# GLA unit in the gated-linear-attention phase rewritten: batched chunk-pair states, 64×64 score blocks, plain fp32 matmuls in place of hi/lo splits

A Trainium2 kernel in Tile, reviewed for correctness before it was run.

## The reference

~~~python
import math
import jax, jax.numpy as jnp
from jax import lax
import numpy as np
D_MODEL = 1024
BATCH = 1
SEQ = 2048
DEPTH = 1
CHUNK = 64
D_MIX = D_MODEL
D_ATT = D_MIX // 2
N_ATT_HEADS = 8
ATT_HEAD_DIM = D_ATT // N_ATT_HEADS
LEFT_CHUNKS = 8
BAND = (LEFT_CHUNKS + 1) * CHUNK
REL_CLIP = 128
D_GLA_V = D_MIX - D_ATT
N_GLA_HEADS = 4
D_GLA_K = D_GLA_V // 2
GLA_HEAD_K = D_GLA_K // N_GLA_HEADS
GLA_HEAD_V = D_GLA_V // N_GLA_HEADS
GLA_LOW_RANK = 16
GLA_TAU = 16.0
D_PLE = 256
LN_EPS = 1e-5
RMS_EPS = 1e-6
DEEPNORM_ALPHA = (2.0 * DEPTH) ** 0.25
DEEPNORM_BETA = (8.0 * DEPTH) ** -0.25
D_IN_PROJ = 4 * D_ATT + 2 * D_GLA_K + 2 * D_GLA_V + GLA_LOW_RANK
kernel_name = "hymba_chunked_attn_gla_deepnorm"
def _split_sizes():
    return (D_ATT, D_ATT, D_ATT, D_ATT, D_GLA_K, D_GLA_K, D_GLA_V, D_GLA_V, GLA_LOW_RANK)
def layer_norm(x, g, b):
    xf = x.astype(jnp.float32)
    mu = jnp.mean(xf, axis=-1, keepdims=True)
    xc = xf - mu
    var = jnp.mean(xc * xc, axis=-1, keepdims=True)
    y = xc * lax.rsqrt(var + LN_EPS) * g.astype(jnp.float32) + b.astype(jnp.float32)
    return y.astype(x.dtype)
def chunk_band_attention(q, k, v, rel_table):
    b, s, h, dh = q.shape
    nc = s // CHUNK
    q = jnp.transpose(q, (0, 2, 1, 3))
    k = jnp.transpose(k, (0, 2, 1, 3))
    v = jnp.transpose(v, (0, 2, 1, 3))
    left = LEFT_CHUNKS * CHUNK
    k_pad = jnp.pad(k, ((0, 0), (0, 0), (left, 0), (0, 0)))
    v_pad = jnp.pad(v, ((0, 0), (0, 0), (left, 0), (0, 0)))
    q_chunks = jnp.moveaxis(q.reshape(b, h, nc, CHUNK, dh), 2, 0)
    qi = jnp.arange(CHUNK)[:, None]
    kj = jnp.arange(BAND)[None, :]
    rel = qi + left - kj
    rel_idx = jnp.clip(rel, -REL_CLIP, REL_CLIP) + REL_CLIP
    bias = rel_table.astype(jnp.float32)[:, rel_idx]
    scale = ATT_HEAD_DIM ** -0.5
    def one_chunk(args):
        c, q_blk = args
        start = c * CHUNK
        k_blk = lax.dynamic_slice_in_dim(k_pad, start, BAND, axis=2)
        v_blk = lax.dynamic_slice_in_dim(v_pad, start, BAND, axis=2)
        sc = jnp.einsum('bhqd,bhkd->bhqk', q_blk, k_blk).astype(jnp.float32) * scale + bias
        valid = (start - left + kj) >= 0
        sc = jnp.where(valid, sc, -1e30)
        pr = jax.nn.softmax(sc, axis=-1)
        return jnp.einsum('bhqk,bhkd->bhqd', pr.astype(v_blk.dtype), v_blk)
    out = lax.map(one_chunk, (jnp.arange(nc), q_chunks))
    out = jnp.transpose(out, (1, 0, 3, 2, 4))
    return out.reshape(b, s, h * dh)
def gla_chunked(q, k, v, log_a):
    b, s, h, dk = q.shape
    dv = v.shape[-1]
    nc = s // CHUNK
    f32 = jnp.float32
    qf = q.astype(f32).reshape(b, nc, CHUNK, h, dk) * (dk ** -0.5)
    kf = k.astype(f32).reshape(b, nc, CHUNK, h, dk)
    vf = v.astype(f32).reshape(b, nc, CHUNK, h, dv)
    L = jnp.cumsum(log_a.astype(f32).reshape(b, nc, CHUNK, h, dk), axis=2)
    L_end = L[:, :, -1:]
    eL = jnp.exp(L)
    e_negL = jnp.exp(-L)
    q_fwd = qf * eL
    a_causal = jnp.einsum('bnthd,bnshd->bnhts', q_fwd, kf * e_negL)
    a_anti = jnp.einsum('bnthd,bnshd->bnhts', qf * e_negL, kf * eL)
    tril = jnp.tril(jnp.ones((CHUNK, CHUNK), dtype=bool))
    att = jnp.where(tril, a_causal, a_anti)
    o_intra = jnp.einsum('bnhts,bnshv->bnthv', att, vf)
    kv = jnp.einsum('bnshd,bnshv->bnhdv', kf * jnp.exp(L_end - L), vf)
    chunk_decay = jnp.exp(L_end[:, :, 0])
    def step(state, inp):
        dec, kv_c = inp
        return dec[..., None] * state + kv_c, state
    init = jnp.zeros((b, h, dk, dv), f32)
    _, s_prev = lax.scan(step, init, (jnp.moveaxis(chunk_decay, 1, 0), jnp.moveaxis(kv, 1, 0)))
    s_prev = jnp.moveaxis(s_prev, 0, 1)
    o_inter = jnp.einsum('bnthd,bnhdv->bnthv', q_fwd, s_prev)
    return (o_intra + o_inter).reshape(b, s, h, dv)
def setup_inputs(seed: int = 0) -> dict:
    key = jax.random.key(seed)
    ks = jax.random.split(key, 20)
    f32 = jnp.float32
    n = jax.random.normal
    x = n(ks[0], (BATCH, SEQ, D_MODEL), f32)
    p = n(ks[1], (DEPTH, BATCH, SEQ, D_PLE), f32)
    ln_in_g = 1.0 + 0.02 * n(ks[2], (D_MODEL,), f32)
    ln_in_b = 0.02 * n(ks[3], (D_MODEL,), f32)
    w_in = n(ks[4], (DEPTH, D_MODEL, D_IN_PROJ), f32) * D_MODEL ** -0.5
    w_gla_gate = n(ks[5], (DEPTH, GLA_LOW_RANK, D_GLA_K), f32) * GLA_LOW_RANK ** -0.5
    b_gla_gate = 0.1 * n(ks[6], (DEPTH, D_GLA_K), f32) + 1.0
    rel_bias = 0.1 * n(ks[7], (DEPTH, N_ATT_HEADS, 2 * REL_CLIP + 1), f32)
    gla_norm_g = 1.0 + 0.02 * n(ks[8], (DEPTH, N_GLA_HEADS, GLA_HEAD_V), f32)
    w_out = n(ks[9], (DEPTH, D_MIX, D_MODEL), f32) * (D_MIX ** -0.5) * DEEPNORM_BETA
    w_ple = n(ks[10], (DEPTH, D_PLE, D_MODEL), f32) * D_PLE ** -0.5
    w_ple_gate = n(ks[11], (DEPTH, D_MODEL, D_MODEL), f32) * D_MODEL ** -0.5
    b_ple_gate = 0.02 * n(ks[12], (DEPTH, D_MODEL), f32)
    ln_g = 1.0 + 0.02 * n(ks[13], (DEPTH, D_MODEL), f32)
    ln_b = 0.02 * n(ks[14], (DEPTH, D_MODEL), f32)
    return {"x": x, "p": p, "ln_in_g": ln_in_g, "ln_in_b": ln_in_b, "w_in": w_in,
            "w_gla_gate": w_gla_gate, "b_gla_gate": b_gla_gate, "rel_bias": rel_bias,
            "gla_norm_g": gla_norm_g, "w_out": w_out, "w_ple": w_ple,
            "w_ple_gate": w_ple_gate, "b_ple_gate": b_ple_gate, "ln_g": ln_g, "ln_b": ln_b}
def reference(x, p, ln_in_g, ln_in_b, w_in, w_gla_gate, b_gla_gate, rel_bias,
              gla_norm_g, w_out, w_ple, w_ple_gate, b_ple_gate, ln_g, ln_b):
    b, s, _ = x.shape
    split_points = np.cumsum(np.array(_split_sizes()))[:-1].tolist()
    h = layer_norm(x, ln_in_g, ln_in_b)
    for i in range(DEPTH):
        proj = h @ w_in[i]
        (aq, ak, av, ag, gq, gk, gv, gg, glr) = jnp.split(proj, split_points, axis=-1)
        att = chunk_band_attention(
            aq.reshape(b, s, N_ATT_HEADS, ATT_HEAD_DIM),
            ak.reshape(b, s, N_ATT_HEADS, ATT_HEAD_DIM),
            av.reshape(b, s, N_ATT_HEADS, ATT_HEAD_DIM),
            rel_bias[i])
        att = att * jax.nn.silu(ag)
        gate_logit = (glr @ w_gla_gate[i] + b_gla_gate[i]).astype(jnp.float32)
        log_a = jax.nn.log_sigmoid(gate_logit) / GLA_TAU
        o = gla_chunked(
            gq.reshape(b, s, N_GLA_HEADS, GLA_HEAD_K),
            gk.reshape(b, s, N_GLA_HEADS, GLA_HEAD_K),
            gv.reshape(b, s, N_GLA_HEADS, GLA_HEAD_V),
            log_a.reshape(b, s, N_GLA_HEADS, GLA_HEAD_K))
        o = o * lax.rsqrt(jnp.mean(o * o, axis=-1, keepdims=True) + RMS_EPS) \
            * gla_norm_g[i].astype(jnp.float32)
        gla = o.reshape(b, s, D_GLA_V).astype(h.dtype) * jax.nn.silu(gg)
        mix = jnp.concatenate([att.astype(h.dtype), gla], axis=-1) @ w_out[i]
        r = DEEPNORM_ALPHA * h + mix
        ple_gate = jax.nn.sigmoid(r @ w_ple_gate[i] + b_ple_gate[i])
        r = r + ple_gate * (p[i] @ w_ple[i])
        h = layer_norm(r, ln_g[i], ln_b[i])
    return h
_first_inputs = setup_inputs
def setup_inputs(seed=0):
    import zlib
    import numpy as np
    out = dict(_first_inputs(seed))
    spreads = {}
    factors = {'ln_in_g': 2.803,
     'ln_in_b': 2.977,
     'w_gla_gate': 3.024,
     'b_gla_gate': 6.109,
     'rel_bias': 8.0,
     'gla_norm_g': 8.0,
     'b_ple_gate': 8.0,
     'ln_g': 2.74,
     'ln_b': 2.873}
    for name, (base, spread) in spreads.items():
        noise = np.random.default_rng([zlib.crc32(name.encode()), seed]).standard_normal(out[name].shape)
        drawn = base * np.exp(spread * noise) if base else spread * noise
        out[name] = __import__('jax').numpy.asarray(drawn.astype(out[name].dtype))
    for name, factor in factors.items():
        out[name] = (out[name] * factor).astype(out[name].dtype)
    return out
_narrow_inputs = setup_inputs
def setup_inputs(seed=0):
    out = dict(_narrow_inputs(seed))
    wider = {'gla_norm_g': 3.91, 'b_ple_gate': 12.0, 'ln_g': 3.09, 'ln_b': 3.08}
    for name, times in wider.items():
        mean = out[name].mean()
        out[name] = (mean + times * (out[name] - mean)).astype(out[name].dtype)
    return out
_drawn_inputs = setup_inputs
def setup_inputs(seed=0):
    import zlib
    import numpy as np
    out = dict(_drawn_inputs(seed))
    spreads = {}
    factors = {'b_ple_gate': 2.668}
    for name, (base, spread) in spreads.items():
        noise = np.random.default_rng([zlib.crc32(name.encode()), seed]).standard_normal(out[name].shape)
        drawn = base * np.exp(spread * noise) if base else spread * noise
        out[name] = __import__('jax').numpy.asarray(drawn.astype(out[name].dtype))
    for name, factor in factors.items():
        out[name] = (out[name] * factor).astype(out[name].dtype)
    return out
~~~

## The kernel before

This version passed the check below.

Parts that the change does not touch are left out, as marked.

~~~python
import heapq
from contextlib import ExitStack
import numpy as np
import concourse.bacc as bacc
import concourse.bass as bass
import concourse.tile as tile
from concourse import mybir
from concourse._compat import with_exitstack
from concourse.bass_utils import run_bass_kernel_spmd
import concourse._compat as _compat
def _quiet(msg, *args, **kwargs):
    kwargs.pop("level", None)
_compat.warn_once_per_call_stack = _quiet
_compat.log.warn_once_per_call_stack = _quiet
try:
    bass.log.warn_once_per_call_stack = _quiet
except Exception:
    pass
F32 = mybir.dt.float32
F32R = mybir.dt.float32r
I32 = mybir.dt.int32
AF = mybir.ActivationFunctionType
OP = mybir.AluOpType
AX = mybir.AxisListType
NEG = -1e30
ALPHA = 2.0 ** 0.25
NU = 61
DELAY = 1
LN_EPS = 1e-5
RMS_EPS = 1e-6
TAU_INV = 1.0 / 16.0
QSCALE = 0.125
# ... lines 33 to 48 left out
):
    nc = tc.nc
    seq = x.shape[0]
    NSB = seq // 1024
    base = ctx.enter_context(tc.tile_pool(name="base", bufs=1))
    pool_w = ctx.enter_context(tc.tile_pool(name="pool_w", bufs=8))
    pool_r = ctx.enter_context(tc.tile_pool(name="pool_r", bufs=2))
    pool_u = ctx.enter_context(tc.tile_pool(name="pool_u", bufs=NU))
    pool_p = ctx.enter_context(tc.tile_pool(name="pool_p", bufs=5))
    pool_t = ctx.enter_context(tc.tile_pool(name="pool_t", bufs=4))
    small = ctx.enter_context(tc.tile_pool(name="small", bufs=4))
    dram = ctx.enter_context(tc.tile_pool(name="dram", bufs=1, space=bass.MemoryType.DRAM))
    pproj = ctx.enter_context(tc.tile_pool(name="pproj", bufs=2, space=bass.MemoryType.PSUM))
    ptp = ctx.enter_context(tc.tile_pool(name="ptp", bufs=1, space=bass.MemoryType.PSUM))
    def U(name, dt=F32):
        return pool_u.tile([128, 512], dt, name=name, tag="u")
# ... lines 65 to 71 left out
    def run_pend(limit, heap=pend):
        while heap and heap[0][0] <= limit:
            heapq.heappop(heap)[2]()
    def step(sd):
        try:
            w = next(sd["gen"])
# ... lines 78 to 83 left out
    def tick():
# ... lines 85 to 87 left out
        for sd in list(sides):
            while not sd["over"] and sd["due"] <= clock["t"]:
                step(sd)
    def set_side(gen, scale=1.0, delay=0.0, limit=None, carry=False):
        sides.append({"gen": gen, "scale": scale, "due": clock["t"] + 1 + delay, "done": 0,
                      "limit": limit, "over": False, "carry": carry})
    def end_sides(every=False):
        for sd in list(sides):
            while not sd["over"] and (every or not sd["carry"]):
# ... lines 97 to 103 left out
    ident = base.tile([128, 128], F32, name="ident")
    anti = base.tile([128, 128], F32, name="anti")
# ... lines 106 to 110 left out
    vecs = base.tile([128, 30], F32, name="vecs")
# ... lines 112 to 114 left out
    hbpg = base.tile([128, 8], F32, name="hbpg")
    nc.vector.tensor_scalar(hbpg, vecs[:, 16:24], 0.5, None, op0=OP.mult)
    nhalf = base.tile([128, 8], F32, name="nhalf")
    nc.vector.memset(nhalf, -0.5)
    state = [[base.tile([128, 128], F32, name=f"st{s}_{i}") for i in range(2)] for s in range(2)]
    for s in range(2):
        nc.vector.memset(state[s][0], 0.0)
    wgt = base.tile([128, 256], F32R, name="wgt")
    def copy_split(src, hi, lo, lo_eng):
        nc.vector.tensor_copy(hi, src)
        lo_eng.tensor_tensor(lo, src, hi.bitcast(F32), op=OP.subtract)
    def rstd_of(var, eps, n):
        v1 = small.tile([128, 4], F32, name="v1")
        nc.vector.tensor_scalar(v1[:, :n], var, eps, None, op0=OP.add)
        r = small.tile([128, 4], F32, name="rstd")
# ... lines 130 to 139 left out
    def pair_stat(sts):
        mv = small.tile([128, 2, 2], F32, name="bmv2")
# ... lines 142 to 144 left out
    def pair_nm(mv, r, n=2):
        nm = small.tile([128, 2], F32, name="nmr2")
        nc.vector.scalar_tensor_tensor(nm[:, :n], mv[:, :n, 0], -1.0, r[:, :n], op0=OP.mult, op1=OP.mult)
        return nm
    def x_stat(xs, blocks):
        sts = []
        for b in blocks:
            st = small.tile([128, 2, 6], F32, name="bst")
# ... lines 153 to 165 left out
    def x_norm(xs, on_act=False):
        for b in range(4):
            st = small.tile([128, 2, 6], F32, name="bst")
            for i, h in enumerate(xs[b]):
                nc.vector.bn_stats(st[:, i, :], h)
            mv = small.tile([128, 2], F32, name="bmv")
# ... lines 172 to 174 left out
            if on_act:
                nm = small.tile([128, 1], F32, name="nmr")
# ... lines 177 to 206 left out
    def w_tile(pool, dt, i, name, tag="w"):
        return pool.tile([128, 1088], dt, name=name, tag=tag)[:, 0:w_cols(i)].rearrange(
# ... lines 209 to 222 left out
    def w_keep(i):
        if keys.count(keys[i]) > 1:
            kept[keys[i]] = d = dram.tile([2, 128, w_cols(i)], F32, name="wkept%d" % i)
# ... lines 226 to 252 left out
    def gemm(i, ks, c0, rhs, evac, last, cols=slice(0, 512), ps=None, lo_last=False):
        w_split(i)
        hi, lo = wt[i]
        if ps is None:
            ps = pproj.tile([128, 512], F32, name="proj")
# ... lines 258 to 274 left out
    AQ, AK, AV, AG, GQ, GK, GV, GG = 0, 4, 8, 12, 16, 18, 20, 24
# ... lines 276 to 278 left out
    I = lambda *ns: [("i", n) for n in ns]
# ... lines 280 to 295 left out
    def load_rows():
        rows = []
        for i in range(2):
            for hf in range(2):
                t = pool_p.tile([128, 640], F32, name="rows", tag="p")
# ... lines 301 to 305 left out
    def ln_store(sb, g, b, hf, y, rows, eng, mul=None):
        (mul or nc.vector).tensor_tensor(y, y, rows[hf], op=OP.mult)
        eng.tensor_tensor(y, y, rows[2 + hf], op=OP.add)
        ln_put(sb, g, b, hf, y)
    def ln_put(sb, g, b, hf, y):
        t0 = sb * 1024 + g * 512 + b * 128
        nc.sync.dma_start(out[t0:t0 + 128, hf * 512:(hf + 1) * 512], y)
    def ln_out(sb, g, rows, ys, pst):
        for b in range(4):
            st = small.tile([128, 2, 6], F32, name="bst")
            pss = []
            for hf in range(2):
                ps = pst()
                for k in range(4):
                    nc.tensor.transpose(ps[:, k * 128:(k + 1) * 128],
                                        ys[hf * 4 + k][:, b * 128:(b + 1) * 128], ident)
                nc.vector.bn_stats(st[:, hf, :], ps)
                pss.append(ps)
                yield
            mv = small.tile([128, 2], F32, name="bmv")
            nc.vector.bn_aggr(mv, st)
            nm = small.tile([128, 1], F32, name="nmu")
# ... lines 328 to 334 left out
            for hf in range(2):
                nc.vector.scalar_tensor_tensor(y[hf], y[hf], r[:, 0:1], rows[hf],
                                               op0=OP.mult, op1=OP.mult)
                nc.gpsimd.tensor_tensor(y[hf], y[hf], rows[2 + hf], op=OP.add)
                ln_put(sb, g, b, hf, y[hf])
            yield
    def ln_last(sb, g, rows, ys, pst):
        st = [small.tile([128, 8, 6], F32, name="bst8") for _ in range(4)]
        y = [[U("ysb"), U("ysb")] for _ in range(4)]
        pss = {}
        def part(b, ks, ps):
            c = lambda k: slice(k % 4 * 128, k % 4 * 128 + 128)
            for k in ks:
                nc.tensor.transpose(ps[:, c(k)], ys[k][:, b * 128:(b + 1) * 128], ident)
            for k in ks:
                nc.vector.bn_stats(st[b][:, k, :], ps[:, c(k)])
# ... lines 351 to 362 left out
        for b in range(4):
            ps = pst(0)
            part(b, range(4), ps)
            nc.scalar.activation(y[b][0], ps, AF.Copy)
            yield 3
        yield 2
# ... lines 369 to 377 left out
        yield 3
        fin(0, 1, nc.gpsimd)
        fin(0, 0, nc.gpsimd)
        yield 1
        for b in range(2, 4):
            pss[b] = pst(b - 2)
            part(b, range(4, 6), pss[b])
        fin(1, 0, nc.gpsimd, nc.gpsimd)
        yield 3.5
        norm(1, 1)
        yield 100
        TT = lambda eng, b, hf, i, op: eng.tensor_tensor(y[b][hf], y[b][hf], rows[2 * i + hf], op=op)
# ... lines 390 to 395 left out
        for b in range(2):
            nc.vector.scalar_tensor_tensor(y[2 + b][1], pss[2 + b], mv[:, b, 0:1], rows[1],
                                           op0=OP.subtract, op1=OP.mult)
        nm = pair_nm(mv, r)
        TT(nc.gpsimd, 1, 1, 1, OP.add)
        ln_put(sb, g, 1, 1, y[1][1])
        for b in (1, 0):
            nc.scalar.activation(y[2 + b][0], y[2 + b][0], AF.Identity, bias=nm[:, b:b + 1], scale=r[:, b:b + 1])
        for b in range(2):
            nc.vector.scalar_tensor_tensor(y[2 + b][1], y[2 + b][1], r[:, b:b + 1], rows[3],
                                           op0=OP.mult, op1=OP.add)
            ln_put(sb, g, 2 + b, 1, y[2 + b][1])
        TT(nc.gpsimd, 3, 0, 0, OP.mult)
        TT(nc.vector, 2, 0, 0, OP.mult)
        TT(nc.vector, 2, 0, 1, OP.add)
        ln_put(sb, g, 2, 0, y[2][0])
        TT(nc.vector, 3, 0, 1, OP.add)
        ln_put(sb, g, 3, 0, y[3][0])
    def silu_evac(ps, k, g, first):
        t = U("t")
        nc.scalar.activation(t, ps, AF.Tanh, scale=0.5)
        if first:
            mix[k][g] = U("mix")
            nc.vector.scalar_tensor_tensor(mix[k][g], t, 1.0, ps, op0=OP.add, op1=OP.mult)
        else:
            nc.vector.scalar_tensor_tensor(t, t, 1.0, ps, op0=OP.add, op1=OP.mult)
            nc.vector.scalar_tensor_tensor(mix[k][g], t, 0.5, mix[k][g], op0=OP.mult, op1=OP.mult)
    Fd = dram.tile([8, 64, 768], F32, name="relrows")
    khist = dram.tile([4, 2, 128, 512], F32, name="khist")
    vhist = dram.tile([2, 4, 2, 2, 128, 512], F32, name="vhist")
    def rel_load():
        ext = pool_t.tile([128, 6, 256], F32, name="ext", tag="t").rearrange("p a b -> p (a b)")[0:8, 0:768]
        nc.sync.dma_start(ext[:, 511:767], relr[:, 0:256])
        return ext
    def rel_rows(ext):
        nc.vector.memset(ext[:, 767:768], 0.0)
        nc.vector.tensor_copy(ext[:, 0:511], ext[:, 511:512].to_broadcast([8, 511]))
        nc.scalar.dma_start(Fd, ext[:, None, :].to_broadcast([8, 64, 768]))
    def gla_phase(sb):
        es = ExitStack()
        gps = es.enter_context(tc.tile_pool(name="glaps", bufs=1, space=bass.MemoryType.PSUM))
        glrT = [U("glrT", F32R), U("glrT", F32R)]
        for t in glrT:
            nc.gpsimd.memset(t.bitcast(F32), 0.0)
        antib = anti.bitcast(I32)[:, None, :].to_broadcast([128, 2, 128])
        att = []
        ps_tp = lambda: ptp.tile([128, 512], F32, name="tp")
        ps_kv = lambda: gps.tile([128, 512], F32, name="kvp")
        ins = {}
        def ev_q(u):
            def ev(ps):
                ins[u, "q"] = U("gq")
                nc.scalar.activation(ins[u, "q"], ps, AF.Copy, scale=QSCALE)
            return ev
        def ev_k(u):
            def ev(ps):
                ins[u, "k"] = U("gk")
                nc.scalar.activation(ins[u, "k"], ps, AF.Copy)
            return ev
        def gemm_v(i, u, b0, lo_last=False, last=False):
# ... lines 456 to 459 left out
            W = [wt[i + n] if nw > 256 else [t.rearrange("p (k a) c -> p k (a c)", a=2) for t in wt[i + n]]
# ... lines 461 to 466 left out
            for b in (b0, b0 + 1):
                if nw > 256 or b == b0:
                    ps = pproj.tile([128, 512], F32, name="proj")
# ... lines 470 to 473 left out
                job = sum(job, [])
                for n, (k, h, m) in enumerate(job):
                    nc.tensor.matmul(ps[:, c0:c0 + nw], lhsT=h[k][g][:, b * 128:(b + 1) * 128],
                                     rhs=W[k // 4][m][:, k % 4, :], start=(n == 0), stop=(n == 23))
                    j += 1
# ... lines 479 to 485 left out
            if nw == 256:
                v = ins[u, "v"][b0 // 2].rearrange("p b c -> p (b c)")
                defer(1, lambda: nc.scalar.activation(v, ps, AF.Copy))
        def ev_vg(ps, u, b):
            v, gl = ins[u, "v"][b // 2][:, b % 2, :], ins[u, "g"]
            nc.scalar.activation(v, ps[:, 0:256], AF.Copy)
            nc.scalar.activation(gl[:, b * 16:b * 16 + 16], ps[:, 256:272], AF.Copy)
            if b == 3:
                defer(3, lambda: ev_g(u % 2, gl))
        def ev_g(g, gl):
            p2 = ps_tp()
            for b in range(4):
                nc.tensor.transpose(p2[0:16, b * 128:(b + 1) * 128], gl[:, b * 16:b * 16 + 16], ident)
            hl = glrT[g]
            nc.scalar.activation(hl[0:16, :], p2[0:16, :], AF.Copy)
            nc.scalar.activation(hl[64:80, :], p2[0:16, :], AF.Copy)
            nc.vector.tensor_tensor(hl[32:48, :], p2[0:16, :], hl[0:16, :].bitcast(F32), op=OP.subtract)
        def state_split(s, i):
            copy_split(state[s][i], *sd[i], nc.vector)
        half = [slice(0, 64), slice(64, 128)]
        gated = {}
        def gates(s, g):
            eL, en, L, kd = (U(n) for n in ("eL", "en", "L", "kd"))
            z = ps_tp()
            nc.tensor.matmul(z, lhsT=wgt[:, s * 128:(s + 1) * 128], rhs=glrT[g], start=True, stop=True)
            bg = bgate[:, s:s + 1]
            yield 1
            nc.scalar.activation(eL, z, AF.Abs, bias=bg)
            nc.scalar.activation(eL, eL, AF.Exp, scale=-1.0)
            nc.vector.tensor_scalar(en, z, bg, 0.0, op0=OP.add, op1=OP.min)
            yield 2
            nc.scalar.activation(eL, eL, AF.Ln, bias=1.0)
            yield 2.2
            nc.vector.tensor_tensor(en, en, eL, op=OP.subtract)
            nc.vector.tensor_tensor_scan(L, mask, en, 0.0, OP.mult, OP.add)
            yield 1.5
            nc.scalar.activation(eL, L, AF.Exp, scale=TAU_INV)
            nc.scalar.activation(en, L, AF.Exp, scale=-TAU_INV)
            Le = c42(L)[:, :, :, 63]
            W = small.tile([128, 4, 2], F32, name="W")
            nc.vector.tensor_tensor(W[:, :, 0], Le[:, :, 0], Le[:, :, 1], op=OP.add)
            nc.vector.tensor_copy(W[:, :, 1], Le[:, :, 1])
            dA = small.tile([128, 4, 2], F32, name="dA")
            yield 1.2
            kn = pool_t.tile([128, 6, 256], F32, name="kn", tag="t").rearrange(
                "p a b -> p (a b)")[:, 0:768].rearrange("p (b a t) -> p b a t", b=4, a=3)
            nc.vector.tensor_tensor(c42(kd), W[:, :, :, None].to_broadcast([128, 4, 2, 64]), c42(L),
                                    op=OP.subtract)
            nc.vector.tensor_tensor(kn[:, :, 1, :], Le[:, :, 0:1].to_broadcast([128, 4, 64]),
                                    c42(L)[:, :, 0, :], op=OP.subtract)
            nc.scalar.activation(dA[:, :, 0], W[:, :, 0], AF.Exp, scale=TAU_INV)
            nc.scalar.activation(dA[:, :, 1], Le[:, :, 0], AF.Exp, scale=TAU_INV)
            yield 1.5
            nc.scalar.activation(kd, kd, AF.Exp, scale=TAU_INV)
            nc.scalar.activation(kn[:, :, 1, :], kn[:, :, 1, :], AF.Exp, scale=TAU_INV)
            gated[s, g] = eL, en, kd, kn, dA
        def c42(t):
            return t.rearrange("p (b c t) -> p b c t", c=2, t=64)
        def unit(s, g, before):
            yield from before
            u = 2 * s + g
            q, k = ins.pop((u, "q")), ins.pop((u, "k"))
            v = ins.pop((u, "v"))
            eL, en, kd, kn, dA = gated.pop((s, g))
            qf, kf, qp = (U(n) for n in ("qf", "kf", "qp"))
            qn = pool_t.tile([128, 6, 256], F32, name="qn", tag="t").rearrange("p a b -> p (a b)")[:, 0:512]
            nc.vector.tensor_tensor(kd, kd, k, op=OP.mult)
            nc.gpsimd.tensor_tensor(qf, q, eL, op=OP.mult)
            yield 1.5
            nc.vector.tensor_tensor(kn[:, :, 0:3:2, :], c42(k), c42(en), op=OP.mult)
            nc.gpsimd.tensor_tensor(qn, q, en, op=OP.mult)
            yield 1.5
            nc.vector.tensor_tensor(kn[:, :, 1, :], kn[:, :, 1, :], c42(k)[:, :, 0, :], op=OP.mult)
            nc.gpsimd.tensor_tensor(kf, k, eL, op=OP.mult)
            p2 = ps_kv()
            for b in range(4):
                nc.tensor.transpose(p2[:, b * 128:(b + 1) * 128], kd[:, b * 128:(b + 1) * 128], ident)
            kdT = U("kdTh", F32R), U("kdTl", F32R)
            nc.scalar.activation(kdT[0], p2, AF.Copy)
            nc.vector.tensor_tensor(kdT[1], p2, kdT[0].bitcast(F32), op=OP.subtract)
            yield 1.5
            nc.vector.tensor_copy(c42(qp)[:, :, 0, :], c42(qf)[:, :, 0, :])
            nc.vector.tensor_tensor(c42(qp)[:, :, 1, :], c42(qf)[:, :, 1, :],
                                    dA[:, :, 1:2].to_broadcast([128, 4, 64]), op=OP.mult)
            qs = U("qsh", F32R), U("qsl", F32R)
            copy_split(qp, *qs, nc.gpsimd)
            if g == 0:
                state_split(s, 0)
            yield 1.5
            vh = [U("gvh", F32R).rearrange("p (b c) -> p b c", c=256) for _ in range(2)]
            vl = [U("gvl", F32R).rearrange("p (b c) -> p b c", c=256) for _ in range(2)]
            for i in range(2):
                copy_split(v[i], vh[i], vl[i], nc.gpsimd)
            yield 2
            def scores(bp):
                CN = [gps.tile([128, 2, 2, 128], F32, name=f"CN{h}") for h in range(2)]
                for bb in range(2):
                    b = 2 * bp + bb
                    for a in range(2):
                        t0 = b * 128 + a * 64
                        for h, r in enumerate(half):
                            nc.tensor.matmul(CN[h][:, 0, bb, a * 64:a * 64 + 64],
                                             lhsT=kn[r, b, a:a + 2, :].rearrange("p a t -> p (a t)"),
                                             rhs=qf[r, t0:t0 + 64], start=True, stop=True)
                    c = slice(b * 128, (b + 1) * 128)
                    for h, r in enumerate(half):
                        nc.tensor.matmul(CN[h][:, 1, bb, :], lhsT=kf[r, c], rhs=qn[r, c],
                                         start=True, stop=True)
                for h in range(2):
                    A = att[bp][:, h]
                    C, N = CN[h][:, 0], CN[h][:, 1]
                    nc.scalar.activation(A[0:64], C[0:64], AF.Copy)
                    nc.scalar.activation(A[64:128, :, 64:128], C[64:128, :, 64:128], AF.Copy)
                    nc.vector.copy_predicated(A, antib, N)
            def mid(bp):
                for bb in range(2):
                    b = 2 * bp + bb
                    so, sn = state[s][b % 2], state[s][(b + 1) % 2]
                    kvp = ps_kv()[:, 0:256]
                    for m, (i, w) in enumerate(((0, vh), (0, vl), (1, vh))):
                        nc.tensor.matmul(kvp, lhsT=kdT[i][:, b * 128:(b + 1) * 128], rhs=w[bp][:, bb, :],
                                         start=(m == 0), stop=(m == 2))
                    sh, sl = sd[b % 2]
                    for m, (i, w) in enumerate(((0, sh), (0, sl), (1, sh))):
                        for h, r in enumerate(half):
                            nc.tensor.matmul(O[h][:, b, :], lhsT=qs[i][r, b * 128:(b + 1) * 128],
                                             rhs=w[r, :], start=(m == 0), stop=False)
                    for h in range(2):
                        nc.tensor.matmul(O[h][:, b, :], lhsT=att[bp][:, h, bb, :],
                                         rhs=v[bp][:, bb, h * 128:(h + 1) * 128], start=False, stop=True)
                    for h in range(2):
                        r = slice(64 * h, 64 * h + 64)
                        nc.vector.scalar_tensor_tensor(sn[r, :], so[r, :], dA[r, b, 0:1],
                                                       kvp[r, h * 128:(h + 1) * 128], op0=OP.mult, op1=OP.add)
                    if g == 0 or b < 3:
                        state_split(s, (b + 1) % 2)
                    yield 2.2
            scores(0)
            yield 2.2
            scores(1)
            yield 1.5
            O = [gps.tile([128, 4, 128], F32, name=f"O{h}") for h in range(2)]
            for bp in range(2):
                yield from mid(bp)
            set_side(tail(s, g, O), carry=True)
        def tail(s, g, O):
            sq = [U(f"sq{h}").rearrange("p (b d) -> p b d", b=4) for h in range(2)]
            for h in range(2):
                nc.scalar.activation(sq[h], O[h], AF.Square)
            yield 2
            rs = []
            for h in range(2):
                ss = small.tile([128, 4], F32, name="ss")
                nc.vector.tensor_reduce(ss, sq[h], axis=AX.X, op=OP.add)
                nc.vector.tensor_scalar(ss, ss, 1.0 / 128.0, None, op0=OP.mult)
                rs.append(rstd_of(ss, RMS_EPS, 4))
            yield 4
            for h in range(2):
                nc.vector.tensor_tensor(sq[h], O[h], rs[h][:, :, None].to_broadcast([128, 4, 128]),
                                        op=OP.mult)
            yield 3
            for h in range(2):
                p2 = gps.tile([128, 4, 128], F32, name=f"O{h}").rearrange("p a b -> p (a b)")
                for b in range(4):
                    nc.tensor.transpose(p2[:, b * 128:(b + 1) * 128], sq[h][:, b, :], ident)
                mix[4 + 2 * s + h][g] = U("mix")
                nc.scalar.activation(mix[4 + 2 * s + h][g], p2, AF.Copy,
                                     scale=gnorm[:, 2 * s + h:2 * s + h + 1])
                yield 2
# ... lines 655 to 663 left out
        def head(idx):
            names = ("O0", "O1", "tp")
            n = [0]
            def bank():
                n[0] += 1
                m = names[n[0] % 3]
                return ps_tp() if m == "tp" else gps.tile([128, 4, 128], F32, name=m).rearrange(
                    "p a b -> p (a b)")
            pss = [gps.tile([128, 4, 128], F32, name=f"CN{i}").rearrange("p a b -> p (a b)")
                    for i in range(2)]
            lo, hi = slice(0, 256), slice(256, 512)
            E = mybir.EngineType
            xs = edge["x0"]
            def side():
                yield from ln_T(0, xs, bank, range(2, 4))
                for b0 in (0, 2):
                    for v in x_stat(edge["x"], (b0, b0 + 1)):
# ... lines 681 to 687 left out
                for r in (0, 32, 64):
                    r = slice(r, r + 16)
                    nc.vector.tensor_copy(wgt[r, :], wgr[r, :])
                nc.vector.tensor_tensor(wgt[r, :], wgr[r, :], wgt[r, :].bitcast(F32), op=OP.subtract)
                rel_rows(edge.pop("ext"))
                for _ in ln_T(1, edge["x"], bank):
                    yield 2
            with tc.manual_schedule(engines={E.DVE, E.Activation, E.Pool}):
# ... lines 696 to 706 left out
                w_split(0)
                for k, _ in enumerate(ln_T(0, xs, bank, range(0, 2))):
                    if k == 1:
                        w_split(1, "act")
# ... lines 711 to 728 left out
                set_side(side(), delay=8, scale=0.9)
                gemm_v(idx[0], 0, 0, True)
                for m in (2, 3):
                    gemm(idx[m], 8, 0, h_rhs(0), None, False, lo, pss[m - 2], True)
                gemm_v(idx[0], 0, 2)
                for m in (2, 3):
                    gemm(idx[m], 8, 0, h_rhs(0), (ev_q, ev_k)[m - 2](0), False, hi, pss[m - 2])
                end_sides()
                end_pend()
        turn = [0]
        def ps_any():
            turn[0] += 1
            return gps.tile([128, 4, 128], F32, name=("CN0", "CN1", "O0", "O1")[turn[0] % 4]).rearrange(
                "p a b -> p (a b)")
        yield ps_any
        if sb:
            four(a, 0, 0)
        else:
            head(a)
        fixed = lambda name, dt=F32: pool_p.tile([128, 640], dt, name=name, tag="p")[:, 0:512]
        mask = fixed("smask")
        nc.gpsimd.memset(mask, 1.0)
        nc.gpsimd.memset(mask.rearrange("p (c t) -> p c t", t=64)[:, :, 0:1], 0.0)
        sd = []
        for i in range(2):
            t = fixed("sd", F32R)
            sd.append((t[:, 0:128], t[:, 128:256]))
            t = fixed(f"att{i}")
            nc.gpsimd.memset(t, 0.0)
            att.append(t.rearrange("p (h b t) -> p h b t", h=2, b=2))
        end_sides()
        end_pend()
        set_side(unit(0, 0, gates(0, 0)))
        for idx, s, g in ((a, 0, 1), (b4, 1, 0), (b4, 1, 1)):
            early = gates(s, g)
            set_side(early, delay=14 if s else 21, carry=True)
            four(idx, s, g)
            end_sides()
            sides[:] = [sd_ for sd_ in sides if sd_["gen"] is not early]
            end_pend()
            set_side(unit(s, g, early))
        for n in range(2):
            for g in range(2):
                gemm(gg[n], 8, 0, h_rhs(g),
                     lambda ps, n=n, g=g: silu_evac(ps, 4 + n, g, False), g == 1)
        end_sides()
        end_pend()
        def close():
            end_sides(True)
            es.close()
        edge["close"] = close
    def attn_phase(sb):
        es = ExitStack()
        aps = None
        Q = {}
        K = {}
        V = {}
        def ev_q(pr, g):
            def ev(ps):
                qh = [U("qh", F32R), U("qh", F32R)]
                ql = [U("ql", F32R), U("ql", F32R)]
                for h in range(2):
                    r = slice(64 * h, 64 * h + 64)
                    for d in (h, 1 - h):
                        o = slice(64 * d, 64 * d + 64)
                        nc.scalar.activation(qh[h][o, :], ps[r, :], AF.Copy, scale=QSCALE)
                    for d in (h, 1 - h):
                        o = slice(64 * d, 64 * d + 64)
                        nc.vector.scalar_tensor_tensor(ql[h][o, :], ps[r, :], QSCALE,
                                                       qh[h][r, :].bitcast(F32),
                                                       op0=OP.mult, op1=OP.subtract)
                Q[pr, g] = qh, ql
            return ev
        def ev_k(pr, g):
            def ev(ps):
                for h in range(2):
                    K[pr, g, h] = t = U("k", F32R)
                    r = slice(64 * h, 64 * h + 64)
                    o = slice(64 - 64 * h, 128 - 64 * h)
                    nc.scalar.activation(t[r, :], ps[r, :], AF.Copy)
                    nc.vector.tensor_tensor(t[o, :], ps[r, :], t[r, :].bitcast(F32), op=OP.subtract)
                    if g == 1 and sb + 1 < NSB:
                        nc.sync.dma_start(khist[pr, h], t.bitcast(F32))
            return ev
        def gemm_v(i, pr, g, last):
            w_split(i)
            w_split(i + 1)
            W = [[t.rearrange("p (k a) c -> p k (a c)", a=2) for t in wt[i + n]] for n in range(2)]
            for bp in range(2):
                ps = pproj.tile([128, 512], F32, name="proj")
                for bb in range(2):
                    c = slice((2 * bp + bb) * 128, (2 * bp + bb) * 128 + 128)
                    for k in range(8):
                        for n, (h, m) in enumerate(((hT_hi, 0), (hT_lo, 0), (hT_hi, 1))):
                            nc.tensor.matmul(ps[:, bb * 256:bb * 256 + 256], lhsT=h[k][g][:, c],
                                             rhs=W[k // 4][m][:, k % 4, :],
                                             start=(k == 0 and n == 0), stop=(k == 7 and n == 2))
                        if k % 3 == 2 or k == 7:
                            tick()
                defer(1, lambda ps=ps, bp=bp: ev_v(ps, pr, g, bp))
            if last:
                w_done(i)
                w_done(i + 1)
        def ev_v(ps, pr, g, bp):
            p5 = ps.rearrange("p (b e h d) -> p b e h d", b=2, e=2, h=2)
            for e in range(2):
                t = U("v", F32R)
                t4 = t.rearrange("p (b h d) -> p b h d", b=2, h=2)
                nc.scalar.activation(t4[:, :, :, 0:64], p5[:, :, e], AF.Copy)
                nc.vector.tensor_tensor(t4[:, :, :, 64:128], p5[:, :, e],
                                        t4[:, :, :, 0:64].bitcast(F32), op=OP.subtract)
                if e == 0:
                    V[pr, g, bp] = t
                if e or g and sb + 1 < NSB:
                    nc.sync.dma_start(vhist[sb % 2, pr + e, g, bp], t.bitcast(F32))
        def v_load(pr, g, bp):
            V[pr, g, bp] = t = U("v", F32R)
            nc.sync.dma_start(t.bitcast(F32), vhist[(sb if g >= 0 else sb - 1) % 2, pr, g % 2, bp])
        def hist(pr, h):
            if sb == 0:
# ... lines 849 to 853 left out
        def load_bias(pr, h):
            f = Fd[:]
            bias[pr, h] = t = pool_p.tile([128, 640], F32, name="bias", tag="p")
            nc.gpsimd.memset(t[64:128, 0:64], NEG)
            nc.gpsimd.memset(t[0:64, 576:640], NEG)
            with tc.issue_after(queued[-1]):
                for r0 in (0, 64):
                    nc.sync.dma_start(t[r0:r0 + 64, r0:r0 + 576], bass.AP(
                        tensor=f.tensor, offset=f.offset + (2 * pr + h) * 64 * 768 + 127,
                        ap=[[767, 64], [1, 576]]))
        steps = [(pr, g, h, qp, a) for pr in range(4) for g in range(2) for h in range(2)
                 for qp in range(2) for a in range(2)]
        st = {}
        pts = {}
        pvs = {}
        att = {}
        def blk(n):
            pr, g, h, qp, a = steps[n]
            i = sb * 8 + g * 4 + 2 * qp + a
            return i, min(i, 4) + 1
        def S(n):
            pr, g, h, qp, a = steps[n]
            qh, ql = Q[pr, g]
            i, nkb = blk(n)
            j = 2 * qp + a
            ncol = nkb * 128
            ps = aps.tile([128, 1024], F32, name="S")
            lq = qh[h][:, j * 128:(j + 1) * 128]
            r = slice(64 * h, 64 * h + 64)
            ll = ql[h][:, j * 128:(j + 1) * 128]
            n_cur = min(nkb, j + 1) * 128
# ... lines 885 to 888 left out
            for d0, gi, c0, n1 in parts:
                kt = K[pr, gi, h]
                nc.tensor.matmul(ps[:, d0:d0 + n1], lhsT=lq, rhs=kt[:, c0:c0 + n1],
                                 start=True, stop=False)
                nc.tensor.matmul(ps[:, d0:d0 + n1], lhsT=ll, rhs=kt[:, c0:c0 + n1],
                                 start=False, stop=True)
            P = pool_p.tile([128, 640], F32, name="P", tag="p")
            s4 = small.tile([128, 4], F32, name="s4")
# ... lines 897 to 909 left out
        def T(n):
            a = steps[n][4]
            i, nkb = blk(n)
            P, _ = st.pop(n)
            if a == 0:
                pts[n // 2] = (pool_t.tile([128, 6, 256], F32R, name="PTh", tag="t"),
                               pool_t.tile([128, 6, 256], F32R, name="PTl", tag="t"))
# ... lines 917 to 920 left out
            for b0 in range(0, nkb, 3):
                nb = min(3, nkb - b0)
                ps = aps.tile([128, 3, 128], F32, name="PT", bufs=2)
# ... lines 924 to 929 left out
        def PV(n):
# ... lines 931 to 933 left out
            if qp == 0:
                pvs[pr, g, h] = aps.tile([128, 512], F32, name="PV")
# ... lines 936 to 961 left out
        def attn():
            N = len(steps)
# ... lines 964 to 985 left out
        for pr in range(4):
            odd = pr % 2
            idx = take(4)
            for g in range(2):
# ... lines 990 to 1009 left out
                if aps is None:
                    edge.pop("close")()
                    aps = es.enter_context(tc.tile_pool(name="attnps", bufs=1, space=bass.MemoryType.PSUM))
# ... lines 1013 to 1025 left out
    def mix_split(g):
        for k in (4, 5, 0, 1, 2, 3, 6, 7):
            mh[k][g] = U("mh", F32R)
            if g == 1 and k < 4:
                ml[k][g] = pool_p.tile([128, 640], F32R, name="mlp", tag="p")[:, 0:512]
# ... lines 1031 to 1035 left out
    def out_phase(sb):
        es = ExitStack()
        ops = es.enter_context(tc.tile_pool(name="outps", bufs=1, space=bass.MemoryType.PSUM))
        ps_tq = lambda: ops.tile([128, 512], F32, name="tq", bufs=3)
# ... lines 1040 to 1042 left out
        def p_T(g):
            big = lambda name, dt: pool_t.tile([128, 6, 256], dt, name=name, tag="t")
# ... lines 1045 to 1076 left out
        def r_sum(s, g):
            y = ys[g][s] = U("y")
            nc.gpsimd.tensor_tensor(y, hT_hi[s][g].bitcast(F32), hT_lo[s][g].bitcast(F32), op=OP.add)
        def ev_y(s, g, cols=slice(0, 512)):
            def ev(ps):
                t = U("t")[:, cols]
# ... lines 1083 to 1106 left out
        for g in range(2):
# ... lines 1108 to 1117 left out
            else:
# ... lines 1119 to 1127 left out
                if not nxt:
                    bank = lambda n: ptp.tile([128, 512], F32, name="tp") if n else ps_tq()
# ... lines 1130 to 1136 left out
            last = [(hf, s) for hf in range(2) for s in range(whole, 8)]
            def half(hf, s):
                c = slice(hf * 256, hf * 256 + 256)
                gemm(idx[s], 8, 0, h_rhs(g), ev_y(s, g, c), hf == 1, c)
            E = mybir.EngineType
# ... lines 1142 to 1175 left out
_INS = ["x", "p", "wi", "wv", "wo", "wpg", "wple", "vec", "lnrow", "relr", "wgate"]
# ... lines 1177 to 1203 left out
def build(ins, body):
    nc = bacc.Bacc("TRN2", target_bir_lowering=False, num_devices=1)
    args = [nc.dram_tensor(f"in_{n}_dram", ins[n].shape, mybir.dt.from_np(ins[n].dtype),
                           kind="ExternalInput").ap() for n in _INS]
    seq = ins["x"].shape[0]
    o = nc.dram_tensor("out_0_dram", (seq, 1024), F32, kind="ExternalOutput").ap()
# ... lines 1210 to 1219 left out
~~~

## The change

The rewrite shortens the GLA unit. All four key-value products of a unit go into one PSUM bank and are copied out once, and the four states are then chained on VectorE in SBUF. Scores are computed only for the 64×64 blocks that are used, and the inter-chunk and intra-chunk products accumulate in one bank per head. Plain fp32 operands replace the float32r hi/lo splits, which frees several SBUF slots and removes most of the small per-block steps.

~~~diff
--- before.py
+++ after.py
@@ -436,9 +436,8 @@
         gps = es.enter_context(tc.tile_pool(name="glaps", bufs=1, space=bass.MemoryType.PSUM))
         glrT = [U("glrT", F32R), U("glrT", F32R)]
         for t in glrT:
             nc.gpsimd.memset(t.bitcast(F32), 0.0)
-        antib = anti.bitcast(I32)[:, None, :].to_broadcast([128, 2, 128])
         att = []
         ps_tp = lambda: ptp.tile([128, 512], F32, name="tp")
         ps_kv = lambda: gps.tile([128, 512], F32, name="kvp")
         ins = {}
@@ -499,10 +498,8 @@
             hl = glrT[g]
             nc.scalar.activation(hl[0:16, :], p2[0:16, :], AF.Copy)
             nc.scalar.activation(hl[64:80, :], p2[0:16, :], AF.Copy)
             nc.vector.tensor_tensor(hl[32:48, :], p2[0:16, :], hl[0:16, :].bitcast(F32), op=OP.subtract)
-        def state_split(s, i):
-            copy_split(state[s][i], *sd[i], nc.vector)
         half = [slice(0, 64), slice(64, 128)]
         gated = {}
         def gates(s, g):
             eL, en, L, kd = (U(n) for n in ("eL", "en", "L", "kd"))
@@ -546,88 +543,74 @@
             u = 2 * s + g
             q, k = ins.pop((u, "q")), ins.pop((u, "k"))
             v = ins.pop((u, "v"))
             eL, en, kd, kn, dA = gated.pop((s, g))
-            qf, kf, qp = (U(n) for n in ("qf", "kf", "qp"))
-            qn = pool_t.tile([128, 6, 256], F32, name="qn", tag="t").rearrange("p a b -> p (a b)")[:, 0:512]
+            qf, kf, qp, qn = (U(n) for n in ("qf", "kf", "qp", "qn"))
             nc.vector.tensor_tensor(kd, kd, k, op=OP.mult)
             nc.gpsimd.tensor_tensor(qf, q, eL, op=OP.mult)
             yield 1.5
+            p2 = ps_kv()
+            for b in range(4):
+                nc.tensor.transpose(p2[:, b * 128:(b + 1) * 128], kd[:, b * 128:(b + 1) * 128], ident)
+            kdT = U("kdT")
+            nc.scalar.activation(kdT, p2, AF.Copy)
             nc.vector.tensor_tensor(kn[:, :, 0:3:2, :], c42(k), c42(en), op=OP.mult)
             nc.gpsimd.tensor_tensor(qn, q, en, op=OP.mult)
             yield 1.5
             nc.vector.tensor_tensor(kn[:, :, 1, :], kn[:, :, 1, :], c42(k)[:, :, 0, :], op=OP.mult)
             nc.gpsimd.tensor_tensor(kf, k, eL, op=OP.mult)
-            p2 = ps_kv()
+            yield 1.5
+            kv = ps_kv()
             for b in range(4):
-                nc.tensor.transpose(p2[:, b * 128:(b + 1) * 128], kd[:, b * 128:(b + 1) * 128], ident)
-            kdT = U("kdTh", F32R), U("kdTl", F32R)
-            nc.scalar.activation(kdT[0], p2, AF.Copy)
-            nc.vector.tensor_tensor(kdT[1], p2, kdT[0].bitcast(F32), op=OP.subtract)
-            yield 1.5
+                for h, r in enumerate(half):
+                    nc.tensor.matmul(kv[r, b * 128:(b + 1) * 128],
+                                     lhsT=kdT[:, b * 128 + 64 * h:b * 128 + 64 * h + 64],
+                                     rhs=v[b // 2][:, b % 2, h * 128:(h + 1) * 128], start=True, stop=True)
+            kvs = U("kvs")
+            nc.scalar.activation(kvs, kv, AF.Copy)
+            sts = fixed("sts").rearrange("p (b d) -> p b d", d=128)
+            st = [state[s][g], sts[:, 0, :], sts[:, 1, :], sts[:, 2, :], state[s][1 - g]]
             nc.vector.tensor_copy(c42(qp)[:, :, 0, :], c42(qf)[:, :, 0, :])
             nc.vector.tensor_tensor(c42(qp)[:, :, 1, :], c42(qf)[:, :, 1, :],
                                     dA[:, :, 1:2].to_broadcast([128, 4, 64]), op=OP.mult)
-            qs = U("qsh", F32R), U("qsl", F32R)
-            copy_split(qp, *qs, nc.gpsimd)
-            if g == 0:
-                state_split(s, 0)
-            yield 1.5
-            vh = [U("gvh", F32R).rearrange("p (b c) -> p b c", c=256) for _ in range(2)]
-            vl = [U("gvl", F32R).rearrange("p (b c) -> p b c", c=256) for _ in range(2)]
-            for i in range(2):
-                copy_split(v[i], vh[i], vl[i], nc.gpsimd)
+            for b in range(4):
+                nc.vector.scalar_tensor_tensor(st[b + 1], st[b], dA[:, b, 0:1], kvs[:, b * 128:(b + 1) * 128],
+                                               op0=OP.mult, op1=OP.add)
             yield 2
-            def scores(bp):
-                CN = [gps.tile([128, 2, 2, 128], F32, name=f"CN{h}") for h in range(2)]
-                for bb in range(2):
-                    b = 2 * bp + bb
-                    for a in range(2):
-                        t0 = b * 128 + a * 64
-                        for h, r in enumerate(half):
-                            nc.tensor.matmul(CN[h][:, 0, bb, a * 64:a * 64 + 64],
-                                             lhsT=kn[r, b, a:a + 2, :].rearrange("p a t -> p (a t)"),
-                                             rhs=qf[r, t0:t0 + 64], start=True, stop=True)
-                    c = slice(b * 128, (b + 1) * 128)
+            C = [gps.tile([128, 4, 128], F32, name=f"CN{h}") for h in range(2)]
+            N = [gps.tile([128, 4, 128], F32, name=f"O{h}")[:, :, 0:64] for h in range(2)]
+            for b in range(4):
+                t0 = b * 128
+                for c, o, t in ((0, 0, 0), (2, 1, 1), (1, 0, 1)):
                     for h, r in enumerate(half):
-                        nc.tensor.matmul(CN[h][:, 1, bb, :], lhsT=kf[r, c], rhs=qn[r, c],
+                        nc.tensor.matmul(C[h][half[o], b, t * 64:t * 64 + 64], lhsT=kn[r, b, c, :],
+                                         rhs=qf[r, t0 + t * 64:t0 + t * 64 + 64], start=True, stop=True)
+                for o in range(2):
+                    t1 = slice(t0 + o * 64, t0 + o * 64 + 64)
+                    for h, r in enumerate(half):
+                        nc.tensor.matmul(N[h][half[o], b, :], lhsT=kf[r, t1], rhs=qn[r, t1],
                                          start=True, stop=True)
+            for h in range(2):
+                nc.scalar.activation(att[h][half[0]], C[h][half[0]], AF.Copy)
+                nc.scalar.activation(att[h][half[1], :, 64:128], C[h][half[1], :, 64:128], AF.Copy)
+            for h in range(2):
+                for o, r in enumerate(half):
+                    c = slice(64 * o, 64 * o + 64)
+                    nc.vector.copy_predicated(att[h][r, :, c],
+                                              anti.bitcast(I32)[r, None, c].to_broadcast([64, 4, 64]),
+                                              N[h][r])
+            yield 4
+            O = [gps.tile([128, 4, 128], F32, name=f"O{h}") for h in range(2)]
+            for b in range(4):
+                for h, r in enumerate(half):
+                    nc.tensor.matmul(O[h][:, b, :], lhsT=qp[r, b * 128:(b + 1) * 128], rhs=st[b][r, :],
+                                     start=(b == 0), stop=False, skip_group_check=True)
+            for b in range(4):
                 for h in range(2):
-                    A = att[bp][:, h]
-                    C, N = CN[h][:, 0], CN[h][:, 1]
-                    nc.scalar.activation(A[0:64], C[0:64], AF.Copy)
-                    nc.scalar.activation(A[64:128, :, 64:128], C[64:128, :, 64:128], AF.Copy)
-                    nc.vector.copy_predicated(A, antib, N)
-            def mid(bp):
-                for bb in range(2):
-                    b = 2 * bp + bb
-                    so, sn = state[s][b % 2], state[s][(b + 1) % 2]
-                    kvp = ps_kv()[:, 0:256]
-                    for m, (i, w) in enumerate(((0, vh), (0, vl), (1, vh))):
-                        nc.tensor.matmul(kvp, lhsT=kdT[i][:, b * 128:(b + 1) * 128], rhs=w[bp][:, bb, :],
-                                         start=(m == 0), stop=(m == 2))
-                    sh, sl = sd[b % 2]
-                    for m, (i, w) in enumerate(((0, sh), (0, sl), (1, sh))):
-                        for h, r in enumerate(half):
-                            nc.tensor.matmul(O[h][:, b, :], lhsT=qs[i][r, b * 128:(b + 1) * 128],
-                                             rhs=w[r, :], start=(m == 0), stop=False)
-                    for h in range(2):
-                        nc.tensor.matmul(O[h][:, b, :], lhsT=att[bp][:, h, bb, :],
-                                         rhs=v[bp][:, bb, h * 128:(h + 1) * 128], start=False, stop=True)
-                    for h in range(2):
-                        r = slice(64 * h, 64 * h + 64)
-                        nc.vector.scalar_tensor_tensor(sn[r, :], so[r, :], dA[r, b, 0:1],
-                                                       kvp[r, h * 128:(h + 1) * 128], op0=OP.mult, op1=OP.add)
-                    if g == 0 or b < 3:
-                        state_split(s, (b + 1) % 2)
-                    yield 2.2
-            scores(0)
-            yield 2.2
-            scores(1)
-            yield 1.5
-            O = [gps.tile([128, 4, 128], F32, name=f"O{h}") for h in range(2)]
-            for bp in range(2):
-                yield from mid(bp)
+                    nc.tensor.matmul(O[h][:, b, :], lhsT=att[h][:, b, :],
+                                     rhs=v[b // 2][:, b % 2, h * 128:(h + 1) * 128],
+                                     start=False, stop=True, skip_group_check=True)
+            yield 1
             set_side(tail(s, g, O), carry=True)
         def tail(s, g, O):
             sq = [U(f"sq{h}").rearrange("p (b d) -> p b d", b=4) for h in range(2)]
             for h in range(2):
@@ -748,15 +731,12 @@
         fixed = lambda name, dt=F32: pool_p.tile([128, 640], dt, name=name, tag="p")[:, 0:512]
         mask = fixed("smask")
         nc.gpsimd.memset(mask, 1.0)
         nc.gpsimd.memset(mask.rearrange("p (c t) -> p c t", t=64)[:, :, 0:1], 0.0)
-        sd = []
-        for i in range(2):
-            t = fixed("sd", F32R)
-            sd.append((t[:, 0:128], t[:, 128:256]))
-            t = fixed(f"att{i}")
+        for h in range(2):
+            t = fixed(f"att{h}")
             nc.gpsimd.memset(t, 0.0)
-            att.append(t.rearrange("p (h b t) -> p h b t", h=2, b=2))
+            att.append(t.rearrange("p (b t) -> p b t", b=4))
         end_sides()
         end_pend()
         set_side(unit(0, 0, gates(0, 0)))
         for idx, s, g in ((a, 0, 1), (b4, 1, 0), (b4, 1, 1)):
~~~

## The check

The check is the build for the chip, then a run in the instruction-level simulator with its race detector on. The run must end, and the outputs must be finite and agree with the reference within bounds. The ways it can end:

A. it passes
B. a data race: two accesses to the same memory (SBUF, PSUM or DRAM) that nothing orders, a PSUM bank conflict among them
C. a semaphore race: a wait that different increments can meet, or an increment or clear that is not ordered with a wait and can change what the wait sees
D. deadlock or hang: instructions wait on each other for ever, whether the build finds the cycle, the simulator stops, or the run times out
E. NaN or inf turns up in an output or on the way
F. wrong values: finite, but they differ from the reference by more than the check allows
G. a read of memory that was never written or still holds another tile's data, or an access out of bounds
H. the build refuses the kernel: no space, an operand or instruction that the hardware rules do not allow, or a check of the builder such as low-precision accumulation
I. the chip stops the program with an error

## The review, before the run

**Accumulation in O (least trusted place).** Each `O[h]` is `[128, 4, 128]` fp32, exactly one 2 KiB bank. Four groups are now open in it together. By the Trainium skill's PSUM page, a start clears the written-bits of the whole bank over the quadrants it writes, so a start per `b` would be dangerous if later groups reopened the bank. The code uses `start=(b == 0)`, with M=128 covering all four quadrants. Blocks 1–3 find clear bits and overwrite; the `att` matmuls find set bits and add. Block 0 must go first on PE: `st[1]` is computed from `st[0]`, `qp` is shared, and program order agrees. `skip_group_check=True` covers the group rule.

**Score blocks.** The triples `(0,0,0)`, `(2,1,1)`, `(1,0,1)` give keys0×q0 in rows 0–63, cols 0–63; keys1×q1 in rows 64–127, cols 64–127; decayed keys0×q1 in rows 0–63, cols 64–127. Rows 64–127, cols 0–63 of `C` are never written. The copies read `C[h][half[0]]` and `C[h][half[1], :, 64:128]`, so they skip that block. In `att` it keeps its memset zero, because `copy_predicated` now touches only the diagonal blocks. `N` writes columns 0–63 of each block and only those are read. The mask `anti.bitcast(I32)[r, None, c]` broadcast to `[64, 4, 64]` matches `N[h][r]`.

**Key-value products and states.** `kdT[:, b*128+64h : +64]` holds head h's 64 channels over 128 tokens; with `v[b // 2][:, b % 2, ...]` it yields `[64, 128]` at `kv[r, ...]`. Eight matmuls cover the whole bank before the `kvs` copy. The chain ends in `state[s][1 - g]`: g=0 goes from state 0 to 1, g=1 from 1 to 0, so the next 1024-token block again starts at state 0. `state[s][1]` is fully written before its first read. `sts[:, 3, :]` is neither written nor read.

**PE tiles.** Row tile h writes only bank `CN{h}` or `O{h}`, so two row tiles never share a bank. `kv` uses K=128 and two column tiles on disjoint partitions, which is allowed. The operands are plain F32.

**PSUM slots.** The tags are still `CN0`, `CN1`, `O0`, `O1`, `kvp`; with `pproj` 2 and `ptp` 1 that makes 8 banks. `kv` reuses the slot of `p2` after the copy to `kdT`, on which it depends anyway.

**Slot order against the previous tail.** `tail` is carried over and reopens tag `O{h}` for its transposes. If the new `O1` were traced before those, its release would need the new `sq` tiles, which follow the old `mix` tile in tag "u", and that would be a cycle.
- `N` in between is harmless: its readers write only `att`.
- The new `O` comes 1.5+1.5+1.5+2+4 = 10.5 after the gates. The tail's second transpose comes 2+4+3+2 = 11 after its first step.
- A unit now takes 11.5 plus leftover gates, instead of 20.5. It normally ends well inside the next `four`, whose length the delays 14 and 21 suggest is at least 22 ticks.
- With at most 9.4 ticks of gates left over, the tail's reopening precedes the new `O`. The margin is thin and part of `four` is not shown.

**SBUF slots.** Tag "p" has 5: `smask`, `att0`, `att1` and one `sts` per unit, so two `sts` can coexist. Units run one at a time. In tag "u" the unit allocates six tiles (`qf, kf, qp, qn, kdT, kvs`) instead of eleven. `pool_t` loses `qn`.

**Reuse of `att`, `state`, `v`.** These are ordinary tile accesses, so Tile orders write-after-read. No removed name (`sd`, `antib`, `state_split`) remains in the shown code.

**Numerics.** Full fp32 replaces three-term splits, so precision does not fall. Exponents are unchanged, so no new overflow appears.

Chances: A 82%, B 2%, C 1%, D 6%, E 1%, F 3%, G 2%, H 3%, I 0%.

Forecast: A

## The result

The version passed the check. It also gave the right result on a Trainium2 chip.

## Which parts matter

Each of these was run through the same check:

- the change without its part at lines 440 to 440 (from `antib = anti.bitcast(I32)[:, None, :].to_broadcast([128, 2, 128])`) of the kernel before: passed the check

## Why

**Accumulation in the O banks.** Each `O[h]` is 4 × 128 fp32, exactly one 2 KiB bank. The rewrite changes the order of accumulation in it. The old code finished the state and `att` matmuls of one `b` before opening the next. The new code issues the state matmuls of all four `b` first, then all four `att` matmuls, so four groups are open at once.

What keeps the sums right is `start=(b == 0)`. The Trainium skill's PSUM page says a start clears the written-bits over the whole bank in the quadrants written, and leaves the data.
- The block 0 matmul has M=128, so it clears all four quadrants.
- Blocks 1 to 3 then find clear bits and overwrite.
- The `att` matmuls, with `start=False`, find set bits and add.

The order is held because the framework keeps matmuls into one bank of one tensor in code order on TensorE's queue. A start on every `b` would have left only block 3's bits set. The `att` matmuls of blocks 0, 1 and 2 would then overwrite, and the state term would be lost in three of four blocks: finite, wrong values (not run).

**Score blocks.** `kn` holds chunk-0 keys at index 0, chunk-0 keys decayed to the chunk end at 1, and chunk-1 keys at 2. The triples `((0, 0, 0), (2, 1, 1), (1, 0, 1))` put these at keys0×q0, keys1×q1 and keys0×q1. The old slice `kn[r, b, a:a + 2, :]` gave the same three useful blocks plus one unused block.

That fourth block of `C` is now never written. Both copies avoid it: `C[h][half[0]]` and `C[h][half[1], :, 64:128]`. One plain copy of all of `C[h]` would read PSUM bytes that this tile never wrote (not run). In `att` the block keeps the zeros of `nc.gpsimd.memset(t, 0.0)`, since `copy_predicated` now touches only the diagonal blocks.

**States.** `st = [state[s][g], ..., state[s][1 - g]]` makes the unit with g=0 go from state 0 to state 1, and g=1 from 1 back to 0. The next 1024-token block starts at state 0 again. A fixed start at state 0 would have made g=1 read the old state (not run). `O` reads `st[0]` to `st[3]`, all kept in separate buffers until their matmuls run.

**Tiles of the array.** Row tile h writes only banks `CN{h}` and `O{h}`, so two row tiles never meet in a bank. In `kv` the two heads use column tiles on disjoint partitions with K=128.

**Slots.** Tag "p" has 5 slots. It held `smask`, two `sd` and two `att`; it now holds `smask`, two `att` and room for two `sts`. Tag "u" goes from 11 tiles per unit to 6. `fixed` is defined below `unit`, but the generator body runs only after that line.

**The carried tail.** In code order an old tail's reopened `O1` must not fall between the next unit's accumulation tile `O1` and that unit's `sq` tiles. There the tail's transposes would wait for the new `O1`. Its release needs the new `sq` tiles, and they queue behind the old `mix` tile of tag "u", which those transposes feed. The build passed, so no such cycle arose.

**What is not settled.** The part-out run only restored the `antib` line, which nothing reads any more; it tells nothing about the accumulation, the blocks or the slots. How many ticks separate the tail from the next `O1` is not shown, since part of `four` and of the stepping code is left out.

## On a chip

A simulator pass alone leaves open whether the written-bits of PSUM and concurrent array tiles behave on silicon as modelled; the result says the chip also gave the right output. That the kernel does not depend on bits left by an earlier program rests on the code, where each changed group's bank is opened by a start, and on the Trainium skill's PSUM page, which says such bits persist.

## The review in hindsight

The forecast was right. The deciding step was following the written-bits through the O bank: "Blocks 1–3 find clear bits and overwrite; the `att` matmuls find set bits and add." The check of the unwritten quarter of `C` against both copies, and the walk of `state[s][g]` over g, closed the other two likely faults from the code alone.

One argument was weak. For the need that block 0 goes first, the review wrote "`st[1]` is computed from `st[0]`, `qp` is shared, and program order agrees". Neither shared inputs nor the chain on VectorE orders the block 1 matmul after the block 0 matmul, and ready work may be reordered. What orders them is that matmuls into one bank of one tensor keep their code order on PE's queue.

The slot argument about the tail named the right cycle and counted the yields correctly (9.4, 10.5, 11). Its last step rested on an estimate of the length of `four`, and the review said so.

## What to carry to other kernels

When matmuls into one PSUM bank are regrouped so that several accumulation groups are open together, recheck every start flag: a start clears the bits of the whole bank over the quadrants it writes, so while those groups are open only the first matmul issued in each bank and quadrant may carry it, the groups there must use disjoint columns, and something must keep that matmul first. When a product is cut to the blocks that are used, list each block never written and check that every reader skips it. When a part-out run restores a definition that nothing reads, it says nothing about the rest of the change.
